# A change to a kernel

A Trainium2 kernel in Tile for eight cores. Each change is traced through the code before it is run; then its result is given, and at the end why.

## The inputs

From the reference program:

~~~python
D_MODEL = 1024
BATCH = 1
SEQ = 512
DEPTH = 1
GRID_W = 64
CTX_LEN = 256
RET_HEADS = 4
RET_QK = 128
RET_V = 256
RET_CHUNK = 128
RET_ROPE_BASE = 10000.0
MLA_HEADS = 8
MLA_NOPE = 64
MLA_ROPE = 32
MLA_V = 64
MLA_Q_RANK = 384
MLA_KV_RANK = 256
ROPE_BASE = 10000.0
Q_BLOCK = 128
D_FF = -(-8 * D_MODEL // (3 * 256)) * 256
IN_SPLITS = (RET_HEADS * RET_QK, RET_HEADS * RET_QK, RET_HEADS * RET_V, RET_HEADS * RET_V,
             MLA_Q_RANK, MLA_KV_RANK, MLA_ROPE, D_MODEL, D_MODEL)
IN_WIDTH = sum(IN_SPLITS)
LN_EPS = 1e-5
RMS_EPS = 1e-6
kernel_name = 'hybrid_retention_mla_prefix_dit_block'
_drawn_inputs = setup_float32
def setup_float32(seed: int = 0) -> dict:
    key = jax.random.key(0)
    ks = jax.random.split(key, 22)
    f32 = jnp.float32
    beta = (8.0 * DEPTH) ** -0.25
    def nrm(k, shape, scale):
        return jax.random.normal(k, shape, f32) * scale
    dec0 = jnp.log(jnp.exp2(5.0 + jnp.arange(RET_HEADS, dtype=f32)) - 1.0)
    return {
        'x': nrm(ks[0], (BATCH, SEQ, D_MODEL), 1.0),
        'c': nrm(ks[1], (BATCH, D_MODEL), 1.0),
        'ctx': nrm(ks[2], (BATCH, CTX_LEN, D_MODEL), 1.0),
        'c_ctx': nrm(ks[3], (D_MODEL,), 1.0),
        'w_ada': nrm(ks[4], (DEPTH, D_MODEL, 6 * D_MODEL), D_MODEL ** -0.5),
        'b_ada': nrm(ks[5], (DEPTH, 6 * D_MODEL), 0.02),
        'w_in': nrm(ks[6], (DEPTH, D_MODEL, IN_WIDTH), D_MODEL ** -0.5),
        'ret_decay_f': dec0 + nrm(ks[7], (DEPTH, RET_HEADS), 0.1),
        'ret_decay_b': dec0 + nrm(ks[8], (DEPTH, RET_HEADS), 0.1),
        'w_ret_o': nrm(ks[9], (DEPTH, RET_HEADS * RET_V, D_MODEL), beta * (RET_HEADS * RET_V) ** -0.5),
        'mla_q_norm': 1.0 + nrm(ks[10], (DEPTH, MLA_Q_RANK), 0.02),
        'w_uq': nrm(ks[11], (DEPTH, MLA_Q_RANK, MLA_HEADS * (MLA_NOPE + MLA_ROPE)), MLA_Q_RANK ** -0.5),
        'mla_kv_norm': 1.0 + nrm(ks[12], (DEPTH, MLA_KV_RANK), 0.02),
        'w_ukv': nrm(ks[13], (DEPTH, MLA_KV_RANK, MLA_HEADS * (MLA_NOPE + MLA_V)), MLA_KV_RANK ** -0.5),
        'w_mla_o': nrm(ks[14], (DEPTH, MLA_HEADS * MLA_V, D_MODEL), beta * (MLA_HEADS * MLA_V) ** -0.5),
        'w_out': nrm(ks[15], (DEPTH, D_MODEL, D_MODEL), beta * D_MODEL ** -0.5),
        'ln1_g': 1.0 + nrm(ks[16], (DEPTH, D_MODEL), 0.02),
        'ln1_b': nrm(ks[17], (DEPTH, D_MODEL), 0.02),
        'w_gu': nrm(ks[18], (DEPTH, D_MODEL, 2 * D_FF), D_MODEL ** -0.5),
        'w_down': nrm(ks[19], (DEPTH, D_FF, D_MODEL), beta * D_FF ** -0.5),
        'ln2_g': 1.0 + nrm(ks[20], (DEPTH, D_MODEL), 0.02),
        'ln2_b': nrm(ks[21], (DEPTH, D_MODEL), 0.02),
    }
def setup_float32(seed=0):
    import zlib
    import numpy as np
    out = dict(_drawn_inputs(seed))
    spreads = {}
    factors = {'ctx': 3.847,
     'b_ada': 3.48,
     'mla_q_norm': 8.0,
     'w_uq': 4.912,
     'mla_kv_norm': 8.0,
     'ln1_g': 2.773,
     'ln1_b': 2.757,
     'ln2_g': 2.942,
     'ln2_b': 2.748}
    for name, (base, spread) in spreads.items():
        noise = np.random.default_rng([zlib.crc32(name.encode()), seed]).standard_normal(out[name].shape)
        drawn = base * np.exp(spread * noise) if base else spread * noise
        out[name] = __import__('jax').numpy.asarray(drawn.astype(out[name].dtype))
    for name, factor in factors.items():
        out[name] = (out[name] * factor).astype(out[name].dtype)
    return out
def setup_inputs():
    return {k: jnp.asarray(v).astype(jnp.bfloat16) for k, v in setup_float32(0).items()}
~~~

## The kernel

This version passes the check below. Parts that the changes do not touch are left out, as marked.

~~~python
import numpy as np
import ml_dtypes
from concourse import mybir
import concourse.bass as bass
from concourse.kernels.custom_comms.operand import DstId, remote_transfer
from concourse.libnrt import PhysicalAddress, get_dma_mask_from_physical, logical_to_physical_core_id
BF = mybir.dt.bfloat16
F32 = mybir.dt.float32
HF = mybir.dt.float16
ACT = mybir.ActivationFunctionType
ALU = mybir.AluOpType
AX = mybir.AxisListType
C8 = ("core_a", "core_b", "hbm")
G8 = [list(range(8))]
ds = bass.ds
ALPHA = 2.0 ** 0.25
def input_shard_spec():
    return {"w_ada": (None, C8, None), "c": (None, C8), "c_ctx": (C8,)}
def _tables():
    bf = ml_dtypes.bfloat16
    t = {}
    t["ident"] = np.eye(128, dtype=np.float32).astype(bf)
# ... lines 23 to 33 left out
        own = slice(256 * u, 256 * u + 256)
# ... lines 35 to 43 left out
    for b, ps in enumerate((row, col)):
# ... lines 45 to 76 left out
    um = np.zeros((24, 14), np.float32)
    for q in range(24):
        um[q, q // 2] = 1.0
        um[q, 12] = -1.0 if q % 2 == 0 else 0.0
        um[q, 13] = float(q % 2)
# ... lines 82 to 90 left out
def kernel(tc, ins, outs):
    nc = tc.nc
    T = {k: nc.inline_tensor(v, name="tb_" + k) for k, v in _tables().items()}
    V, S, PE, GP, SY = nc.vector, nc.scalar, nc.tensor, nc.gpsimd, nc.sync
    with tc.sbuf_pool(name="sb", bufs=1) as sb, tc.psum_pool(name="ps", bufs=8) as pp:
        tags = {"w1": "A", "pT": "A", "wdn": "A", "wdq": "B", "bc": "B", "wg": "C", "mf": "C", "kvc": "D", "sil": "D",
                "va": "E", "acts": "E", "xs": "F", "fd": "F", "dexp": "G", "ubd": "G", "wro": "Q", "o2": "Q", "dtm": "J", "ax": "J", "il": "H", "q1": "H", "rel": "I",
                "q2": "I", "rtab": "L", "axa": "L", "hc": "M", "xa": "M",
                "esq": "N", "tq": "N", "wuq": "O", "tt": "O", "wada": "P", "late": "P"}
        def T_(name, shape, dt=BF):
            return sb.tile(list(shape), dt, name=name, tag=tags.get(name, name))
        def PS(shape=(128, 512), dt=F32):
            return pp.tile(list(shape), dt, name="ps", tag="ps")
        def load(dst, src, gate=None, eng=SY):
            i = eng.dma_start(out=dst, in_=src)
            if gate is not None:
                tc.add_manual_dep(i.ins, gate.ins.name,
                                  mybir.DependencyInfo(mybir.DependencyClass.Sync, mybir.DependencyReason.DATA), reason="pace")
            return i
        dum = T_("dum", (128, 2), F32)
        V.memset(dum[:], 0.0)
        S.activation(out=dum[:], in_=dum[:], func=ACT.Silu)
# ... lines 113 to 115 left out
        ident = T_("ident", (128, 128))
        load(ident[:], T["ident"][:, :])
        wada = T_("wada", (128, 6144))
# ... lines 119 to 126 left out
        ada2r = T_("ada2r", (128, 8, 32), F32)
        strx = T_("strx", (128, 2, 256))
        e2r = T_("e2r", (128, 8, 480), HF)
        retr = T_("retr", (128, 4, 512))
        mlr = T_("mlr", (128, 4, 256))
        zrv = T_("zrv", (128, 4, 512))
        tar = T_("tar", (128, 4, 512))
# ... lines 134 to 139 left out
        ET = mybir.EngineType
        with tc.collective(replica_groups=G8, shared_outs=[r[:] for r in recv], sems=len(names)) as cc, \
                tc.manual_schedule(engines={ET.PE, ET.DVE, ET.Activation, ET.Pool}):
            sem = {n: cc.sems[i] for i, n in enumerate(names)}
            def bcast(name, dst, src):
                inc = cc.remote_dma_broadcast_einops(dst, src, remote_sem=sem[name], repeat="R p f -> S p R f")
                cc.wait_inc(sem[name], inc, acquire=[dst])
            def send(name, items, acquire, only=None, local=None, fused=False):
                plans = {me: items(me) for me in range(8)}
                def mask(base, node, a, b):
                    pa, pb = (logical_to_physical_core_id(base + r, node, trn_type="TRN2") for r in (a, b))
                    return get_dma_mask_from_physical(pa, pb), pb
                def count(base, node, me):
                    return sum(bin(mask(base, node, s, me)[0]).count("1") for s in range(8) for it in plans[s] if it[0] == me)
                total = 0
                for arm in tc.SwitchCoreId([ET.Pool], n=512):
                    me = arm.logical % 8
                    base = arm.logical - me
                    if fused:
                        per = 16 // len(plans[me])
                        trs = []
                        for i, (r, dst, src) in enumerate(plans[me]):
                            m, pd = mask(base, arm.node_id_4, me, r)
                            mine = ((1 << per) - 1) << (i * per)
                            assert m & mine == mine
                            pa = PhysicalAddress.from_phys(pd, node_id=arm.node_id_4)
                            trs.append(remote_transfer(dst_ids=[DstId(rid=pa.rid, pnc=pa.pnc)], dma_engine_mask=mine, remote_sem=sem[name].sem, src=src, dst=dst))
                        cc.remote_dma_fused(trs)
                        total = 16
                        continue
                    for r, dst, src in plans[me]:
                        m, pd = mask(base, arm.node_id_4, me, r)
                        pa = PhysicalAddress.from_phys(pd, node_id=arm.node_id_4)
                        cc.remote_dma(dst, src, remote_sem=sem[name], pid=pa.pnc, routing_id=pa.rid, dma_engine_mask=m,
                                      local_sem=sem[name + "L"] if local is not None else None)
                    if local is not None:
                        n_l = sum(bin(mask(base, arm.node_id_4, me, r)[0]).count("1") for r, _, _ in plans[me])
                        cc.wait_inc(sem[name + "L"], n_l, acquire_for_writing=local, block_collective=True)
                    total = count(base, arm.node_id_4, me)
                    if only is not None and me == only:
                        cc.wait_inc(sem[name], total, acquire=acquire)
                if only is None:
                    cc.wait_inc(sem[name], total, acquire=acquire)
            def quad(me):
                return [me - me % 4 + i for i in range(4)]
            decr = T_("decr", (128, 2))
# ... lines 186 to 198 left out
            load(pc[:], T["pc"][:, :, :][ds(pid, 1), :, :].rearrange("a p f -> (a p) f"), eng=GP)
            half = T_("half", (128, 2), F32)
            GP.memset(half[:], -0.5)
            def warm(n):
                w_ = PS()
                for _ in range(n):
                    PE.matmul(w_[:], lhsT=ones[:, 0:128], rhs=ones[:], start=True, stop=True)
# ... lines 206 to 390 left out
            def vmm(t):
                for k in range(8):
                    PE.matmul(pvv[:, t, :], lhsT=hT[:, k, t * 128:(t + 1) * 128], rhs=w1[:, k, 256:512], start=k == 0, stop=k == 7)
# ... lines 394 to 404 left out
            pck = PS((128, 384))
            for k in range(8):
                PE.matmul(pck[:], lhsT=hc[:, k, :], rhs=w1[:, k, 128:512], start=k == 0, stop=k == 7)
            for i in (1, 5, 0, 4):
                V.tensor_scalar(out=kd[:, i, :], in0=pck[:, 0:128], scalar1=dm[:, 1024 + i:1025 + i], scalar2=None, op0=ALU.mult)
            vc = T_("vc", (128, 256))
            S.copy(out=vc[:], in_=pck[:, 128:384])
            pat_ = PS((128, 2, 256))
            for j in range(2):
                PE.matmul(pat_[:, j, :], lhsT=kq[:, 0, j * 128:(j + 1) * 128], rhs=kq[:, 1, :], start=True, stop=True)
            wuhs = wuh[:].rearrange("p c h (b s e) -> p (c h) b s e", s=2, e=8)
            for s_ in range(2):
                V.tensor_copy(out=wuhs[:, :, 6:8, s_, :], in_=wuhs[:, :, 4:6, 1 - s_, :])
            psp = PS((128, 2, 256))
            pso = PS((128, 2, 256))
            sts = T_("sts", (128, 2, 256))
# ... lines 421 to 432 left out
            load(wro[:], ins["w_ret_o"][0].rearrange("(k p) c -> p k c", p=128)[:, :, ds(g * 256, 256)], gST)
            wmo = T_("wmo", (128, 4, 256))
            load(wmo[:], ins["w_mla_o"][0].rearrange("(k p) c -> p k c", p=128)[:, :, ds(g * 256, 256)], gST)
            for hh in range(2):
                V.tensor_copy(out=kTa[64:96, hh, :].rearrange("p (r t) -> p r t", r=8), in_=e2r[64:96, :, 192:288])
            pq = [PS((128, 256)) for _ in range(2)]
            for hh in range(2):
                for c in range(3):
                    PE.matmul(pq[hh][:], lhsT=wuh[:, c, hh, :], rhs=e2r[:, 0:4, 288 + c * 64:352 + c * 64], start=c == 0, stop=c == 2)
            qa = T_("qa", (128, 2, 256), HF)
            q1 = T_("q1", (128, 2, 256), F32)
            q2 = T_("q2", (128, 2, 256), F32)
# ... lines 445 to 456 left out
                for nn in range(2):
                    S.copy(out=kTa[0:64, hh, nn * 384:(nn + 1) * 384], in_=pk[nn][64 * hh:64 * hh + 64, :])
            S.copy(out=sto[:], in_=pso[:])
            at = T_("at", (128, 2, 256))
            qd = T_("qd", (128, 2, 256))
            kvc = T_("kvc", (128, 2, 768), HF)
            for c in range(2):
                GP.tensor_copy(out=kvc[:, c, :].rearrange("p (r t) -> p r t", r=8), in_=e2r[:, :, c * 96:c * 96 + 96])
            gt = T_("gt", (128, 4, 256))
            def gates(i):
                pg = PS((128, 2, 256))
                for dc in range(2):
                    for k in range(8):
                        PE.matmul(pg[:, dc, :], lhsT=wg[:, k, (i * 2 + dc) * 128:(i * 2 + dc + 1) * 128], rhs=hT[:, k, :], start=k == 0, stop=k == 7)
                S.activation(out=gt[:, i * 2:i * 2 + 2, :], in_=pg[:], func=ACT.Tanh, scale=0.5)
# ... lines 472 to 474 left out
            gQ, gP = [], []
            def s_max(hh):
                for qt in range(2):
                    for nn in range(2):
                        psc = PS((128, 384))
                        PE.matmul(psc[:], lhsT=qa[0:96, hh, qt * 128:(qt + 1) * 128], rhs=kTa[0:96, hh, nn * 384:(nn + 1) * 384], start=True, stop=True)
                        V.tensor_reduce(out=mx[:, hh * 2 + qt, nn:nn + 1], in_=psc[:], axis=AX.X, op=ALU.max)
                hs = slice(hh * 2, hh * 2 + 2)
                V.tensor_tensor(out=nm[:, hs], in0=mx[:, hs, 0], in1=mx[:, hs, 1], op=ALU.max)
                V.tensor_scalar(out=zt[:, hs, 96], in0=nm[:, hs], scalar1=-1.0 / 64, scalar2=None, op0=ALU.mult)
                V.scalar_tensor_tensor(out=zt[:, hs, 97], in0=nm[:, hs], scalar=-1.0 / 64, in1=zt[:, hs, 96], op0=ALU.mult, op1=ALU.subtract)
            def s_row(hh):
                pz = PS((128, 2, 128))
                for i in range(2):
                    PE.matmul(pz[:, i, :], lhsT=zt[:, hh * 2 + i, :], rhs=ident[:], start=True, stop=True)
                gQ.append(V.tensor_copy(out=qa[96:98, hh, :], in_=pz[96:98, :, :].rearrange("p i q -> p (i q)")))
            def s_exp(hh):
                for kk in range(3):
                    psc = PS((128, 2, 256))
                    for j in range(2):
                        kt = kk * 2 + j
                        PE.matmul(psc[:, j, :], lhsT=kTa[0:98, hh, kt * 128:(kt + 1) * 128], rhs=qa[0:98, hh, :], start=True, stop=True)
                    gP.append(S.activation(out=pT[:, hh, kk * 2:kk * 2 + 2, :], in_=psc[:], func=ACT.Exp))
# ... lines 498 to 500 left out
            wguv = ins["w_gu"][0].rearrange("(k p) c -> p k c", p=128)
            def load_wgu(k, gate):
                for ab in range(2):
                    load(wgu[:, k:k + 2, ab, :], wguv[:, k:k + 2, ds(g * 704 + 2816 * ab, 704)], gate)
            s_max(0)
            V.tensor_tensor(out=at[:].rearrange("p j i -> p (j i)"), in0=pat_[:].rearrange("p j i -> p (j i)"), in1=dm[:, 0:512], op=ALU.mult)
            psg = PS((128, 2, 256))
            for t in range(2):
                for k in range(8):
                    PE.matmul(psg[:, t, :], lhsT=hT[:, k, t * 128:(t + 1) * 128], rhs=w1[:, k, 512:768], start=k == 0, stop=k == 7)
            s_row(0)
            V.tensor_tensor(out=qd[:], in0=kq[:, 1:2, :].broadcast_to([128, 2, 256]), in1=dm[:, 512:1024].rearrange("p (a b) -> p a b", a=2), op=ALU.mult)
            s_exp(0)
            load_wgu(0, gQ[0])
            po = [PS((128, 256)) for _ in range(2)]
# ... lines 516 to 519 left out
                    PE.matmul(po[it][:], lhsT=qd[:, d, it * 128:(it + 1) * 128], rhs=sto[:, d, :], start=False, stop=False)
                for d in range(2):
                    PE.matmul(po[it][:], lhsT=qd[:, d, it * 128:(it + 1) * 128], rhs=strx[:, d, :], start=False, stop=d == 1)
            sgt = T_("sgt", (128, 2, 256))
            S.activation(out=sgt[:], in_=psg[:], func=ACT.Tanh, scale=0.5)
            bst = T_("bst", (128, 2, 6), F32)
            bag = T_("bag", (128, 2, 2), F32)
            s_max(1)
            for it in range(2):
                V.bn_stats(out=bst[:, it, :], in_=po[it][:])
                V.bn_aggr(out=bag[:, it, :], in_=bst[:, it, :])
            rs = T_("rs", (128, 2), F32)
            V.tensor_scalar(out=rs[:], in0=bag[:, :, 1], scalar1=4.0, scalar2=4e-5, op0=ALU.mult, op1=ALU.add)
            GP.tensor_tensor(out=rs[:], in0=rs[:], in1=half[:, 0:2], op=ALU.pow)
            s_row(1)
            s_exp(1)
            V.scalar_tensor_tensor(out=sg[:].rearrange("p a b -> p (a b)"), in0=sgt[:].rearrange("p a b -> p (a b)"), scalar=1.0, in1=psg[:].rearrange("p a b -> p (a b)"), op0=ALU.add, op1=ALU.mult)
            load_wgu(2, gQ[0])
            load_wgu(4, gQ[1])
            ro = T_("ro", (128, 2, 256))
            rr = T_("rr", (128, 2, 256))
            for it in range(2):
                V.tensor_scalar(out=ro[:, it, :], in0=po[it][:], scalar1=bag[:, it, 0:1], scalar2=rs[:, it:it + 1], op0=ALU.subtract, op1=ALU.mult)
                V.tensor_tensor(out=rr[:, it, :], in0=ro[:, it, :], in1=sg[:, it, :], op=ALU.mult)
            for kk in range(2):
                pvm = PS((128, 3, 2, 64))
                for j in range(3):
                    kt = kk * 3 + j
                    for c in range(2):
                        PE.matmul(pvm[:, j].rearrange("p h e -> p (h e)"), lhsT=kvc[:, c, kt * 128:(kt + 1) * 128], rhs=wkh[:, c, 1].rearrange("p h e -> p (h e)"), start=c == 0, stop=c == 1)
                V.tensor_copy(out=va[:, kk * 3:kk * 3 + 3, :, 0:64], in_=pvm[:])
            pa2 = PS((128, 32))
            for j in range(32):
                PE.matmul(pa2[:, j:j + 1], lhsT=wada[:, 2048 + j * 128:2048 + (j + 1) * 128], rhs=sc[:, 0:1], start=True, stop=True)
            ada2 = T_("ada2", (128, 32), F32)
            V.tensor_copy(out=ada2[:], in_=pa2[:])
            ptr = PS((128, 2, 256), BF)
            for it in range(2):
                for vv in range(2):
                    PE.transpose(ptr[:, vv, it * 128:(it + 1) * 128], rr[:, it, vv * 128:(vv + 1) * 128], ident[:])
            rets = T_("rets", (128, 512))
            gRT = V.tensor_copy(out=rets[:], in_=ptr[:].rearrange("p a b -> p (a b)"))
            bcast("A2", ada2r[:], ada2[:])
            send("RT", lambda me: [(r, retr[:, me % 4, :], rets[:]) for r in quad(me)], [retr[:]])
            S.activation(out=dum[:], in_=lg[:, 0:2], func=ACT.Silu)
            gates(0)
            pm = PS((128, 4, 65))
            for hh in range(2):
                for qt in range(2):
# ... lines 569 to 571 left out
            V.reciprocal(out=rc[:], in_=pm[:, :, 64])
            om = T_("om", (128, 4, 64))
            V.tensor_tensor(out=om[:], in0=pm[:, :, 0:64], in1=rc[:].unsqueeze(2).broadcast_to([128, 4, 64]), op=ALU.mult)
            warm(2)
            pmt = PS((128, 256), BF)
            for qt in range(2):
                PE.transpose(pmt[:, qt * 128:(qt + 1) * 128], om[:, qt * 2:qt * 2 + 2, :].rearrange("p h e -> p (h e)"), ident[:])
            mls = T_("mls", (128, 256))
            gML = V.tensor_copy(out=mls[:], in_=pmt[:])
            send("ML", lambda me: [(r, mlr[:, me % 4, :], mls[:]) for r in quad(me)], [mlr[:]])
            load_wgu(6, gRT)
            wdn = T_("wdn", (128, 6, 1024))
            for f0, f1 in ((0, 2), (2, 4), (4, 5)):
                load(wdn[:, f0:f1, :], ins["w_down"][0, ds(g * 704 + f0 * 128, (f1 - f0) * 128), :].rearrange("(c p) d -> p c d", p=128), gML)
# ... lines 586 to 590 left out
                for k in range(8):
                    PE.matmul(pzr[dc][:], lhsT=wro[:, k, dc * 128:(dc + 1) * 128], rhs=retr[:, k // 2, (k % 2) * 256:(k % 2) * 256 + 256], start=k == 0, stop=k == 7)
                V.scalar_tensor_tensor(out=zr[:, dc, :], in0=gt[:, dc, :], scalar=1.0, in1=pzr[dc][:], op0=ALU.add, op1=ALU.mult)
            pzm = [PS((128, 256)) for _ in range(2)]
            zm = T_("zm", (128, 2, 256))
            zz = T_("zz", (128, 512))
            for dc in range(2):
                for k in range(4):
                    PE.matmul(pzm[dc][:], lhsT=wmo[:, k, dc * 128:(dc + 1) * 128], rhs=mlr[:, k, :], start=k == 0, stop=k == 3)
                V.scalar_tensor_tensor(out=zm[:, dc, :], in0=gt[:, 2 + dc, :], scalar=1.0, in1=pzm[dc][:], op0=ALU.add, op1=ALU.mult)
                gZ = V.tensor_tensor(out=zz[:, dc * 256:(dc + 1) * 256], in0=zr[:, dc, :], in1=zm[:, dc, :], op=ALU.add)
            send("Z", lambda me: [(r, zrv[:, me % 4, :], zz[:]) for r in quad(me)], [zrv[:]])
            m2 = T_("m2", (128, 32), F32)
            V.tensor_reduce(out=m2[:], in_=ada2r[:].rearrange("p r f -> p f r"), axis=AX.X, op=ALU.add)
            V.tensor_tensor(out=m2[:], in0=m2[:], in1=vcol[:, 16:48], op=ALU.add)
            own = T_("own", (128, 3, 2), F32)
            AB = T_("AB", (128, 2, 8), F32)
            V.scalar_tensor_tensor(out=AB[:, 0, :], in0=m2[:, 16:24], scalar=1.0, in1=vcol[:, 48:56], op0=ALU.add, op1=ALU.mult)
            V.tensor_scalar(out=own[:, 0, :], in0=m2[:, ds(g * 2, 2)], scalar1=0.5, scalar2=None, op0=ALU.mult)
            V.tensor_copy(out=own[:, 1, :], in_=AB[:, 0, ds(g * 2, 2)])
            V.tensor_tensor(out=own[:, 2, :], in0=own[:, 0, :], in1=own[:, 1, :], op=ALU.mult)
            pxq = PS((128, 2, 256), BF)
            for dc in range(2):
                for t in range(2):
# ... lines 615 to 617 left out
            axa = T_("axa", (128, 2, 256), F32)
            for dc in range(2):
                V.tensor_scalar(out=axa[:, dc, :], in0=ax[:, dc, :], scalar1=own[:, 1, dc:dc + 1], scalar2=None, op0=ALU.mult)
            g2c = T_("g2c", (128, 8))
            V.tensor_copy(out=g2c[:], in_=m2[:, 24:32])
            V.scalar_tensor_tensor(out=AB[:, 1, :], in0=m2[:, 16:24], scalar=1.0, in1=vcol[:, 56:64], op0=ALU.add, op1=ALU.mult)
            V.tensor_tensor(out=AB[:, 1, :], in0=AB[:, 1, :], in1=m2[:, 8:16], op=ALU.add)
            ABb = T_("ABb", (128, 8, 2))
            V.tensor_copy(out=ABb[:].rearrange("p k a -> p a k"), in_=AB[:])
            late = T_("late", (128, 4096))
            g2b = late[:, 0:1024]
            for kk in range(2):
# ... lines 630 to 633 left out
            pu = PS((128, 12, 2))
            def col_sums(f0, f1):
                for f in range(f0, f1):
                    m = 128 if f < 5 else 64
                    for ab in range(2):
                        for k in range(8):
                            PE.matmul(pu[0:m, f * 2 + ab, :], lhsT=wgu[:, k, ab, f * 128:f * 128 + m], rhs=ABb[:, k, :], start=k == 0, stop=k == 7)
            col_sums(0, 1)
            py = [PS((128, 256)) for _ in range(2)]
            ta = T_("ta", (128, 512))
            for dc in range(2):
# ... lines 645 to 660 left out
                        PE.matmul(pss[:, t, i:i + 1], lhsT=src[:, dc, t * 128:(t + 1) * 128], rhs=ones[:, 0:1], start=dc == 0, stop=dc == 1)
            sth = T_("sth", (128, 4), F32)
            gTO = V.tensor_copy(out=sth[:], in_=pss[:].rearrange("p t i -> p (t i)"))
            send("TO", lambda me: [(r, str_[:, me % 4, :], sth[:]) for r in quad(me)]
                 + [(r, trr[:, me % 4, :], tt[:, r % 4].rearrange("q c t p -> q (c t p)")) for r in quad(me)], [str_[:], trr[:]], fused=True)
            bc = T_("bc", (128, 3072))
            for i, nme in enumerate(("ln1_g", "ln1_b")):
# ... lines 668 to 672 left out
            load(gsel[:], T["gsel"][:, :], gTO)
            g4 = T_("g4", (128, 128), F32)
            load(g4[:], T["g4"][:, :], gTO)
            col_sums(1, 6)
            V.tensor_copy(out=us[:, 0:10, :], in_=pu[:, 0:10, :])
            V.tensor_copy(out=us[0:64, 10:12, :], in_=pu[0:64, 10:12, :])
            pf = [None] * 6
            def ffn1(f):
                m = 128 if f < 5 else 64
                pf[f] = PS((128, 2, 256))
                for ab in range(2):
                    for k in range(8):
                        PE.matmul(pf[f][0:m, ab, :], lhsT=wgu[:, k, ab, f * 128:f * 128 + m], rhs=tar[:, k // 2, (k % 2) * 256:(k % 2) * 256 + 256], start=(k == 0 and ab == 0), stop=False)
            st4 = T_("st4", (128, 2, 2), F32)
            mn = T_("mn", (128, 2), F32)
            va_ = T_("va_", (128, 2), F32)
            rs2 = T_("rs2", (128, 2), F32)
            sd = T_("sd", (128, 2), F32)
            mrl = T_("mrl", (128, 2, 12, 2))
            rhl = T_("rhl", (128, 2, 2))
            ffn1(0)
            put = PS((24, 128), BF)
            PE.transpose(put[:], us[:].rearrange("p j a -> p (j a)"), ident[:])
            ubd = T_("ubd", (24, 12, 128))
            V.tensor_tensor(out=ubd[:], in0=put[:].unsqueeze(1).broadcast_to([24, 12, 128]), in1=um[:, 0:12].unsqueeze(2).broadcast_to([24, 12, 128]), op=ALU.mult)
            V.tensor_reduce(out=st4[:].rearrange("p t i -> p (t i)"), in_=str_[:].rearrange("p r f -> p f r"), axis=AX.X, op=ALU.add)
            V.tensor_scalar(out=mn[:], in0=st4[:, :, 0], scalar1=-1.0 / 1024, scalar2=None, op0=ALU.mult)
            V.tensor_scalar(out=va_[:], in0=st4[:, :, 1], scalar1=1.0 / 1024, scalar2=1e-5, op0=ALU.mult, op1=ALU.add)
# ... lines 701 to 705 left out
            V.tensor_copy(out=rhl[:, 0, :], in_=rs2[:])
            V.tensor_tensor(out=rhl[:, 1, :], in0=rs2[:], in1=rhl[:, 0, :], op=ALU.subtract)
            ffn1(1)
            prs = PS((128, 256))
            pmr = PS((24, 256))
            for t in range(2):
                PE.matmul(pmr[:, t * 128:(t + 1) * 128], lhsT=mrl[:, t].rearrange("p j a -> p (j a)"), rhs=ident[:], start=True, stop=True)
# ... lines 713 to 720 left out
            acts = T_("acts", (128, 6, 256))
            def ffn1_close(f):
                m = 128 if f < 5 else 64
                for ab in range(2):
                    PE.matmul(pf[f][0:m, ab, :], lhsT=ubd[:, f * 2 + ab, 0:m], rhs=mr[:], start=False, stop=ab == 1)
                V.tensor_tensor(out=mf[0:m, f], in0=pf[f][0:m], in1=rstd[0:m].unsqueeze(1).broadcast_to([m, 2, 256]), op=ALU.mult)
                S.activation(out=sil[0:m, f, :], in_=mf[0:m, f, 0, :], func=ACT.Silu)
            def ffn1_act(f):
                m = 128 if f < 5 else 64
                V.tensor_tensor(out=acts[0:m, f, :].rearrange("p (t m q) -> p m t q", t=2, m=4), in0=sil[0:m, f, :].rearrange("p (m t q) -> p m t q", t=2, m=4),
                                in1=mf[0:m, f, 1, :].rearrange("p (m t q) -> p m t q", t=2, m=4), op=ALU.mult)
# ... lines 732 to 738 left out
            def ffn2_mm(t, f0, f1):
                for dh in (1, 0):
                    if f0 == 0:
                        pd[t][dh] = PS()
                    for f in range(f0, f1):
                        m = 128 if f < 5 else 64
                        PE.matmul(pd[t][dh][:], lhsT=acts[0:m, f, t * 128:(t + 1) * 128], rhs=wdn[0:m, f, dh * 512:(dh + 1) * 512], start=f == 0, stop=f == 5)
            def ffn2(t):
                S.copy(out=fd[:, t, 512:1024], in_=pd[t][1][:])
                V.tensor_tensor(out=fd[:, t, 0:512], in0=pd[t][0][:], in1=g2b[:, 0:512], op=ALU.mult)
                send("F%d" % t, lambda me: [(r, fr[32 * (me % 4):32 * (me % 4) + 32, t, :], fd[32 * (r % 4):32 * (r % 4) + 32, t, :]) for r in quad(me)], [fr[:, t, :]])
            pr = [None, None]
            def ln2a(t):
# ... lines 752 to 760 left out
                PE.matmul(pst[:], lhsT=g4[:], rhs=a2[:, t, 0:2], start=True, stop=True)
                V.tensor_copy(out=a2[:, t, 2:4], in_=pst[:])
                V.scalar_tensor_tensor(out=r2[:, t, 0:1], in0=a2[:, t, 2:3], scalar=a2[:, t, 2:3], in1=a2[:, t, 3:4], op0=ALU.mult, op1=ALU.subtract)
                V.tensor_scalar(out=r2[:, t, 0:1], in0=r2[:, t, 0:1], scalar1=-1.0, scalar2=1e-5, op0=ALU.mult, op1=ALU.add)
                GP.tensor_tensor(out=r2[:, t, 0:1], in0=r2[:, t, 0:1], in1=half[:, 0:1], op=ALU.pow)
            def ln2b(t):
                V.tensor_scalar(out=o1[:, t, :], in0=pr[t][:], scalar1=a2[:, t, 2:3], scalar2=r2[:, t, 0:1], op0=ALU.subtract, op1=ALU.mult)
                V.tensor_tensor(out=o1[:, t, :], in0=o1[:, t, :], in1=bc[:, 2048:2304], op=ALU.mult)
                V.tensor_tensor(out=o2[:, t, :], in0=o1[:, t, :], in1=bc[:, 2304:2560], op=ALU.add)
                send("N%d" % t, lambda me: [(0, fin[:, t, me, :], o2[:, t, :])], [fin[:, t]], only=0)
            def scale_wdn(f):
                m = 128 if f < 5 else 64
                GP.tensor_tensor(out=wdn[0:m, f, 512:1024], in0=wdn[0:m, f, 512:1024], in1=g2b[0:m, 512:1024], op=ALU.mult)
# ... lines 774 to 779 left out
            frs = T_("frs", (64, 1), F32)
            xn = late[0:64, 1024:2048]
            xa = T_("xa", (64, 1024), HF)
            ffn1(2)
            ffn1_close(0)
            ffn1_act(0)
            for k in range(8):
# ... lines 787 to 808 left out
            ffn1_close(5)
            ffn1_act(4)
            ffn1_act(5)
            ffn2_mm(0, 0, 4)
            ffn2_mm(1, 0, 2)
            ffn2_mm(0, 4, 6)
            ffn2(0)
# ... lines 816 to 826 left out
~~~

## The check

Each version is built for the chip and then run in the instruction-level simulator with its race detector on. The run must end, and the outputs must be finite and agree with the reference within bounds. A version can fail by a data race, a semaphore race, a deadlock, NaN or inf, wrong values, a read of memory that it has not written, or a refusal by the build. The simulator fills memory that was never written with NaN and refuses most reads of bytes that still belong to an earlier tile. Tile gives a tile its slot at its first write; tiles of one tag take their slots in the order in which the code first writes them, while other ready work may be reordered; a deadlock over slots is found when the kernel is built. The race detector takes semaphore waits and drains, with what follows from them, as order. Queue order serves between TensorE's matmuls and transposes, except in the row-tile case below; on another engine it does not order a compute instruction's write after an earlier compute instruction's read, whatever the distance. It also counts as data races, when nothing orders them, two engines on one PSUM bank and 32-partition quadrant, reads included; two matmuls from different row tiles of one tiling mode into one bank and quadrant; and two Pool instructions in which different Q7 cores both read or both write the same 16 partitions, the cores being counted from each operand's start partition. A wait on an engine's compute instruction covers its earlier compute instructions. Most reads of SBUF or PSUM bytes last written under another tensor's name are refused, padding included.

## Change 1, to the kernel above

~~~diff
--- before.py
+++ after.py
@@ -93,7 +93,7 @@
     T = {k: nc.inline_tensor(v, name="tb_" + k) for k, v in _tables().items()}
     V, S, PE, GP, SY = nc.vector, nc.scalar, nc.tensor, nc.gpsimd, nc.sync
     with tc.sbuf_pool(name="sb", bufs=1) as sb, tc.psum_pool(name="ps", bufs=8) as pp:
-        tags = {"w1": "A", "pT": "A", "wdn": "A", "wdq": "B", "bc": "B", "wg": "C", "mf": "C", "kvc": "D", "sil": "D",
+        tags = {"w1": "A", "pT": "B", "wdn": "A", "wdq": "B", "bc": "B", "wg": "C", "mf": "C", "kvc": "D", "sil": "D",
                 "va": "E", "acts": "E", "xs": "F", "fd": "F", "dexp": "G", "ubd": "G", "wro": "Q", "o2": "Q", "dtm": "J", "ax": "J", "il": "H", "q1": "H", "rel": "I",
                 "q2": "I", "rtab": "L", "axa": "L", "hc": "M", "xa": "M",
                 "esq": "N", "tq": "N", "wuq": "O", "tt": "O", "wada": "P", "late": "P"}
@@ -199,6 +199,8 @@
             load(pc[:], T["pc"][:, :, :][ds(pid, 1), :, :].rearrange("a p f -> (a p) f"), eng=GP)
             half = T_("half", (128, 2), F32)
             GP.memset(half[:], -0.5)
+            eps = T_("eps", (128, 1), F32)
+            GP.memset(eps[:], 1e-5)
             def warm(n):
                 w_ = PS()
                 for _ in range(n):
@@ -405,16 +407,25 @@
             pck = PS((128, 384))
             for k in range(8):
                 PE.matmul(pck[:], lhsT=hc[:, k, :], rhs=w1[:, k, 128:512], start=k == 0, stop=k == 7)
+            wuhs = wuh[:].rearrange("p c h (b s e) -> p (c h) b s e", s=2, e=8)
+            for s_ in range(2):
+                V.tensor_copy(out=wuhs[:, :, 6:8, s_, :], in_=wuhs[:, :, 4:6, 1 - s_, :])
             for i in (1, 5, 0, 4):
                 V.tensor_scalar(out=kd[:, i, :], in0=pck[:, 0:128], scalar1=dm[:, 1024 + i:1025 + i], scalar2=None, op0=ALU.mult)
             vc = T_("vc", (128, 256))
             S.copy(out=vc[:], in_=pck[:, 128:384])
+            pq = [PS((128, 256)) for _ in range(2)]
+            for hh in range(2):
+                for c in range(3):
+                    PE.matmul(pq[hh][:], lhsT=wuh[:, c, hh, :], rhs=e2r[:, 0:4, 288 + c * 64:352 + c * 64], start=c == 0, stop=c == 2)
             pat_ = PS((128, 2, 256))
             for j in range(2):
                 PE.matmul(pat_[:, j, :], lhsT=kq[:, 0, j * 128:(j + 1) * 128], rhs=kq[:, 1, :], start=True, stop=True)
-            wuhs = wuh[:].rearrange("p c h (b s e) -> p (c h) b s e", s=2, e=8)
-            for s_ in range(2):
-                V.tensor_copy(out=wuhs[:, :, 6:8, s_, :], in_=wuhs[:, :, 4:6, 1 - s_, :])
+            for hh in range(2):
+                V.tensor_copy(out=kTa[64:96, hh, :].rearrange("p (r t) -> p r t", r=8), in_=e2r[64:96, :, 192:288])
+            at = T_("at", (128, 2, 256))
+            qd = T_("qd", (128, 2, 256))
+            V.tensor_tensor(out=at[:].rearrange("p j i -> p (j i)"), in0=pat_[:].rearrange("p j i -> p (j i)"), in1=dm[:, 0:512], op=ALU.mult)
             psp = PS((128, 2, 256))
             pso = PS((128, 2, 256))
             sts = T_("sts", (128, 2, 256))
@@ -433,12 +444,6 @@
             load(wro[:], ins["w_ret_o"][0].rearrange("(k p) c -> p k c", p=128)[:, :, ds(g * 256, 256)], gST)
             wmo = T_("wmo", (128, 4, 256))
             load(wmo[:], ins["w_mla_o"][0].rearrange("(k p) c -> p k c", p=128)[:, :, ds(g * 256, 256)], gST)
-            for hh in range(2):
-                V.tensor_copy(out=kTa[64:96, hh, :].rearrange("p (r t) -> p r t", r=8), in_=e2r[64:96, :, 192:288])
-            pq = [PS((128, 256)) for _ in range(2)]
-            for hh in range(2):
-                for c in range(3):
-                    PE.matmul(pq[hh][:], lhsT=wuh[:, c, hh, :], rhs=e2r[:, 0:4, 288 + c * 64:352 + c * 64], start=c == 0, stop=c == 2)
             qa = T_("qa", (128, 2, 256), HF)
             q1 = T_("q1", (128, 2, 256), F32)
             q2 = T_("q2", (128, 2, 256), F32)
@@ -457,8 +462,7 @@
                 for nn in range(2):
                     S.copy(out=kTa[0:64, hh, nn * 384:(nn + 1) * 384], in_=pk[nn][64 * hh:64 * hh + 64, :])
             S.copy(out=sto[:], in_=pso[:])
-            at = T_("at", (128, 2, 256))
-            qd = T_("qd", (128, 2, 256))
+            V.tensor_tensor(out=qd[:], in0=kq[:, 1:2, :].broadcast_to([128, 2, 256]), in1=dm[:, 512:1024].rearrange("p (a b) -> p a b", a=2), op=ALU.mult)
             kvc = T_("kvc", (128, 2, 768), HF)
             for c in range(2):
                 GP.tensor_copy(out=kvc[:, c, :].rearrange("p (r t) -> p r t", r=8), in_=e2r[:, :, c * 96:c * 96 + 96])
@@ -503,13 +507,8 @@
                 for ab in range(2):
                     load(wgu[:, k:k + 2, ab, :], wguv[:, k:k + 2, ds(g * 704 + 2816 * ab, 704)], gate)
             s_max(0)
-            V.tensor_tensor(out=at[:].rearrange("p j i -> p (j i)"), in0=pat_[:].rearrange("p j i -> p (j i)"), in1=dm[:, 0:512], op=ALU.mult)
-            psg = PS((128, 2, 256))
-            for t in range(2):
-                for k in range(8):
-                    PE.matmul(psg[:, t, :], lhsT=hT[:, k, t * 128:(t + 1) * 128], rhs=w1[:, k, 512:768], start=k == 0, stop=k == 7)
+            s_max(1)
             s_row(0)
-            V.tensor_tensor(out=qd[:], in0=kq[:, 1:2, :].broadcast_to([128, 2, 256]), in1=dm[:, 512:1024].rearrange("p (a b) -> p a b", a=2), op=ALU.mult)
             s_exp(0)
             load_wgu(0, gQ[0])
             po = [PS((128, 256)) for _ in range(2)]
@@ -520,27 +519,25 @@
                     PE.matmul(po[it][:], lhsT=qd[:, d, it * 128:(it + 1) * 128], rhs=sto[:, d, :], start=False, stop=False)
                 for d in range(2):
                     PE.matmul(po[it][:], lhsT=qd[:, d, it * 128:(it + 1) * 128], rhs=strx[:, d, :], start=False, stop=d == 1)
-            sgt = T_("sgt", (128, 2, 256))
-            S.activation(out=sgt[:], in_=psg[:], func=ACT.Tanh, scale=0.5)
+            s_row(1)
+            s_exp(1)
+            load_wgu(2, gQ[0])
+            load_wgu(4, gQ[0])
+            load_wgu(6, gQ[1])
             bst = T_("bst", (128, 2, 6), F32)
             bag = T_("bag", (128, 2, 2), F32)
-            s_max(1)
             for it in range(2):
                 V.bn_stats(out=bst[:, it, :], in_=po[it][:])
                 V.bn_aggr(out=bag[:, it, :], in_=bst[:, it, :])
             rs = T_("rs", (128, 2), F32)
             V.tensor_scalar(out=rs[:], in0=bag[:, :, 1], scalar1=4.0, scalar2=4e-5, op0=ALU.mult, op1=ALU.add)
             GP.tensor_tensor(out=rs[:], in0=rs[:], in1=half[:, 0:2], op=ALU.pow)
-            s_row(1)
-            s_exp(1)
-            V.scalar_tensor_tensor(out=sg[:].rearrange("p a b -> p (a b)"), in0=sgt[:].rearrange("p a b -> p (a b)"), scalar=1.0, in1=psg[:].rearrange("p a b -> p (a b)"), op0=ALU.add, op1=ALU.mult)
-            load_wgu(2, gQ[0])
-            load_wgu(4, gQ[1])
-            ro = T_("ro", (128, 2, 256))
-            rr = T_("rr", (128, 2, 256))
-            for it in range(2):
-                V.tensor_scalar(out=ro[:, it, :], in0=po[it][:], scalar1=bag[:, it, 0:1], scalar2=rs[:, it:it + 1], op0=ALU.subtract, op1=ALU.mult)
-                V.tensor_tensor(out=rr[:, it, :], in0=ro[:, it, :], in1=sg[:, it, :], op=ALU.mult)
+            psg = PS((128, 2, 256))
+            for t in range(2):
+                for k in range(8):
+                    PE.matmul(psg[:, t, :], lhsT=hT[:, k, t * 128:(t + 1) * 128], rhs=w1[:, k, 512:768], start=k == 0, stop=k == 7)
+            sgt = T_("sgt", (128, 2, 256))
+            S.activation(out=sgt[:], in_=psg[:], func=ACT.Tanh, scale=0.5)
             for kk in range(2):
                 pvm = PS((128, 3, 2, 64))
                 for j in range(3):
@@ -548,21 +545,12 @@
                     for c in range(2):
                         PE.matmul(pvm[:, j].rearrange("p h e -> p (h e)"), lhsT=kvc[:, c, kt * 128:(kt + 1) * 128], rhs=wkh[:, c, 1].rearrange("p h e -> p (h e)"), start=c == 0, stop=c == 1)
                 V.tensor_copy(out=va[:, kk * 3:kk * 3 + 3, :, 0:64], in_=pvm[:])
-            pa2 = PS((128, 32))
-            for j in range(32):
-                PE.matmul(pa2[:, j:j + 1], lhsT=wada[:, 2048 + j * 128:2048 + (j + 1) * 128], rhs=sc[:, 0:1], start=True, stop=True)
-            ada2 = T_("ada2", (128, 32), F32)
-            V.tensor_copy(out=ada2[:], in_=pa2[:])
-            ptr = PS((128, 2, 256), BF)
+            ro = T_("ro", (128, 2, 256))
+            rr = T_("rr", (128, 2, 256))
+            V.scalar_tensor_tensor(out=sg[:].rearrange("p a b -> p (a b)"), in0=sgt[:].rearrange("p a b -> p (a b)"), scalar=1.0, in1=psg[:].rearrange("p a b -> p (a b)"), op0=ALU.add, op1=ALU.mult)
             for it in range(2):
-                for vv in range(2):
-                    PE.transpose(ptr[:, vv, it * 128:(it + 1) * 128], rr[:, it, vv * 128:(vv + 1) * 128], ident[:])
-            rets = T_("rets", (128, 512))
-            gRT = V.tensor_copy(out=rets[:], in_=ptr[:].rearrange("p a b -> p (a b)"))
-            bcast("A2", ada2r[:], ada2[:])
-            send("RT", lambda me: [(r, retr[:, me % 4, :], rets[:]) for r in quad(me)], [retr[:]])
-            S.activation(out=dum[:], in_=lg[:, 0:2], func=ACT.Silu)
-            gates(0)
+                V.tensor_scalar(out=ro[:, it, :], in0=po[it][:], scalar1=bag[:, it, 0:1], scalar2=rs[:, it:it + 1], op0=ALU.subtract, op1=ALU.mult)
+                V.tensor_tensor(out=rr[:, it, :], in0=ro[:, it, :], in1=sg[:, it, :], op=ALU.mult)
             pm = PS((128, 4, 65))
             for hh in range(2):
                 for qt in range(2):
@@ -572,14 +560,30 @@
             V.reciprocal(out=rc[:], in_=pm[:, :, 64])
             om = T_("om", (128, 4, 64))
             V.tensor_tensor(out=om[:], in0=pm[:, :, 0:64], in1=rc[:].unsqueeze(2).broadcast_to([128, 4, 64]), op=ALU.mult)
-            warm(2)
+            pa2 = PS((128, 32))
+            for j in range(32):
+                PE.matmul(pa2[:, j:j + 1], lhsT=wada[:, 2048 + j * 128:2048 + (j + 1) * 128], rhs=sc[:, 0:1], start=True, stop=True)
+            ptr = PS((128, 2, 256), BF)
+            for it in range(2):
+                for vv in range(2):
+                    PE.transpose(ptr[:, vv, it * 128:(it + 1) * 128], rr[:, it, vv * 128:(vv + 1) * 128], ident[:])
             pmt = PS((128, 256), BF)
             for qt in range(2):
                 PE.transpose(pmt[:, qt * 128:(qt + 1) * 128], om[:, qt * 2:qt * 2 + 2, :].rearrange("p h e -> p (h e)"), ident[:])
             mls = T_("mls", (128, 256))
+            rets = T_("rets", (128, 512))
+            gRT = V.tensor_copy(out=rets[:], in_=ptr[:].rearrange("p a b -> p (a b)"))
+            send("RT", lambda me: [(r, retr[:, me % 4, :], rets[:]) for r in quad(me)], [retr[:]])
             gML = V.tensor_copy(out=mls[:], in_=pmt[:])
             send("ML", lambda me: [(r, mlr[:, me % 4, :], mls[:]) for r in quad(me)], [mlr[:]])
-            load_wgu(6, gRT)
+            ada2 = T_("ada2", (128, 32), F32)
+            V.tensor_copy(out=ada2[:], in_=pa2[:])
+            bcast("A2", ada2r[:], ada2[:])
+            S.activation(out=dum[:], in_=lg[:, 0:2], func=ACT.Silu)
+            gates(0)
+            wf5 = T_("wf5", (128, 8, 128))
+            for ab in range(2):
+                S.copy(out=wf5[:, :, 64 * ab:64 * ab + 64], in_=wgu[:, :, ab, 640:704])
             wdn = T_("wdn", (128, 6, 1024))
             for f0, f1 in ((0, 2), (2, 4), (4, 5)):
                 load(wdn[:, f0:f1, :], ins["w_down"][0, ds(g * 704 + f0 * 128, (f1 - f0) * 128), :].rearrange("(c p) d -> p c d", p=128), gML)
@@ -591,6 +595,21 @@
                 for k in range(8):
                     PE.matmul(pzr[dc][:], lhsT=wro[:, k, dc * 128:(dc + 1) * 128], rhs=retr[:, k // 2, (k % 2) * 256:(k % 2) * 256 + 256], start=k == 0, stop=k == 7)
                 V.scalar_tensor_tensor(out=zr[:, dc, :], in0=gt[:, dc, :], scalar=1.0, in1=pzr[dc][:], op0=ALU.add, op1=ALU.mult)
+            m2 = T_("m2", (128, 32), F32)
+            V.tensor_reduce(out=m2[:], in_=ada2r[:].rearrange("p r f -> p f r"), axis=AX.X, op=ALU.add)
+            V.tensor_tensor(out=m2[:], in0=m2[:], in1=vcol[:, 16:48], op=ALU.add)
+            own = T_("own", (128, 3, 2), F32)
+            AB = T_("AB", (128, 2, 8), F32)
+            V.scalar_tensor_tensor(out=AB[:, 0, :], in0=m2[:, 16:24], scalar=1.0, in1=vcol[:, 48:56], op0=ALU.add, op1=ALU.mult)
+            V.tensor_scalar(out=own[:, 0, :], in0=m2[:, ds(g * 2, 2)], scalar1=0.5, scalar2=None, op0=ALU.mult)
+            V.tensor_copy(out=own[:, 1, :], in_=AB[:, 0, ds(g * 2, 2)])
+            V.tensor_tensor(out=own[:, 2, :], in0=own[:, 0, :], in1=own[:, 1, :], op=ALU.mult)
+            g2c = T_("g2c", (128, 8))
+            V.tensor_copy(out=g2c[:], in_=m2[:, 24:32])
+            V.scalar_tensor_tensor(out=AB[:, 1, :], in0=m2[:, 16:24], scalar=1.0, in1=vcol[:, 56:64], op0=ALU.add, op1=ALU.mult)
+            V.tensor_tensor(out=AB[:, 1, :], in0=AB[:, 1, :], in1=m2[:, 8:16], op=ALU.add)
+            ABb = T_("ABb", (128, 8, 2))
+            V.tensor_copy(out=ABb[:].rearrange("p k a -> p a k"), in_=AB[:])
             pzm = [PS((128, 256)) for _ in range(2)]
             zm = T_("zm", (128, 2, 256))
             zz = T_("zz", (128, 512))
@@ -600,15 +619,6 @@
                 V.scalar_tensor_tensor(out=zm[:, dc, :], in0=gt[:, 2 + dc, :], scalar=1.0, in1=pzm[dc][:], op0=ALU.add, op1=ALU.mult)
                 gZ = V.tensor_tensor(out=zz[:, dc * 256:(dc + 1) * 256], in0=zr[:, dc, :], in1=zm[:, dc, :], op=ALU.add)
             send("Z", lambda me: [(r, zrv[:, me % 4, :], zz[:]) for r in quad(me)], [zrv[:]])
-            m2 = T_("m2", (128, 32), F32)
-            V.tensor_reduce(out=m2[:], in_=ada2r[:].rearrange("p r f -> p f r"), axis=AX.X, op=ALU.add)
-            V.tensor_tensor(out=m2[:], in0=m2[:], in1=vcol[:, 16:48], op=ALU.add)
-            own = T_("own", (128, 3, 2), F32)
-            AB = T_("AB", (128, 2, 8), F32)
-            V.scalar_tensor_tensor(out=AB[:, 0, :], in0=m2[:, 16:24], scalar=1.0, in1=vcol[:, 48:56], op0=ALU.add, op1=ALU.mult)
-            V.tensor_scalar(out=own[:, 0, :], in0=m2[:, ds(g * 2, 2)], scalar1=0.5, scalar2=None, op0=ALU.mult)
-            V.tensor_copy(out=own[:, 1, :], in_=AB[:, 0, ds(g * 2, 2)])
-            V.tensor_tensor(out=own[:, 2, :], in0=own[:, 0, :], in1=own[:, 1, :], op=ALU.mult)
             pxq = PS((128, 2, 256), BF)
             for dc in range(2):
                 for t in range(2):
@@ -618,12 +628,6 @@
             axa = T_("axa", (128, 2, 256), F32)
             for dc in range(2):
                 V.tensor_scalar(out=axa[:, dc, :], in0=ax[:, dc, :], scalar1=own[:, 1, dc:dc + 1], scalar2=None, op0=ALU.mult)
-            g2c = T_("g2c", (128, 8))
-            V.tensor_copy(out=g2c[:], in_=m2[:, 24:32])
-            V.scalar_tensor_tensor(out=AB[:, 1, :], in0=m2[:, 16:24], scalar=1.0, in1=vcol[:, 56:64], op0=ALU.add, op1=ALU.mult)
-            V.tensor_tensor(out=AB[:, 1, :], in0=AB[:, 1, :], in1=m2[:, 8:16], op=ALU.add)
-            ABb = T_("ABb", (128, 8, 2))
-            V.tensor_copy(out=ABb[:].rearrange("p k a -> p a k"), in_=AB[:])
             late = T_("late", (128, 4096))
             g2b = late[:, 0:1024]
             for kk in range(2):
@@ -634,11 +638,14 @@
             pu = PS((128, 12, 2))
             def col_sums(f0, f1):
                 for f in range(f0, f1):
-                    m = 128 if f < 5 else 64
-                    for ab in range(2):
+                    for ab in range(2 if f < 5 else 1):
                         for k in range(8):
-                            PE.matmul(pu[0:m, f * 2 + ab, :], lhsT=wgu[:, k, ab, f * 128:f * 128 + m], rhs=ABb[:, k, :], start=k == 0, stop=k == 7)
-            col_sums(0, 1)
+                            PE.matmul(pu[:, f * 2 + ab, :], lhsT=wgu[:, k, ab, f * 128:f * 128 + 128] if f < 5 else wf5[:, k, :], rhs=ABb[:, k, :], start=k == 0, stop=k == 7)
+            col_sums(0, 6)
+            V.tensor_copy(out=us[:, 0:11, :], in_=pu[:, 0:11, :])
+            put = PS((24, 128), BF)
+            PE.transpose(put[:], us[:].rearrange("p j a -> p (j a)"), ident[:])
+            ubd = T_("ubd", (24, 12, 128))
             py = [PS((128, 256)) for _ in range(2)]
             ta = T_("ta", (128, 512))
             for dc in range(2):
@@ -661,6 +668,7 @@
                         PE.matmul(pss[:, t, i:i + 1], lhsT=src[:, dc, t * 128:(t + 1) * 128], rhs=ones[:, 0:1], start=dc == 0, stop=dc == 1)
             sth = T_("sth", (128, 4), F32)
             gTO = V.tensor_copy(out=sth[:], in_=pss[:].rearrange("p t i -> p (t i)"))
+            V.tensor_tensor(out=ubd[:], in0=put[:].unsqueeze(1).broadcast_to([24, 12, 128]), in1=um[:, 0:12].unsqueeze(2).broadcast_to([24, 12, 128]), op=ALU.mult)
             send("TO", lambda me: [(r, str_[:, me % 4, :], sth[:]) for r in quad(me)]
                  + [(r, trr[:, me % 4, :], tt[:, r % 4].rearrange("q c t p -> q (c t p)")) for r in quad(me)], [str_[:], trr[:]], fused=True)
             bc = T_("bc", (128, 3072))
@@ -673,16 +681,18 @@
             load(gsel[:], T["gsel"][:, :], gTO)
             g4 = T_("g4", (128, 128), F32)
             load(g4[:], T["g4"][:, :], gTO)
-            col_sums(1, 6)
-            V.tensor_copy(out=us[:, 0:10, :], in_=pu[:, 0:10, :])
-            V.tensor_copy(out=us[0:64, 10:12, :], in_=pu[0:64, 10:12, :])
+            warm(7)
             pf = [None] * 6
             def ffn1(f):
-                m = 128 if f < 5 else 64
+                if f == 5:
+                    pf[5] = PS((128, 256))
+                    for k in range(8):
+                        PE.matmul(pf[5][:], lhsT=wf5[:, k, :], rhs=tar[:, k // 2, (k % 2) * 256:(k % 2) * 256 + 256], start=k == 0, stop=False)
+                    return
                 pf[f] = PS((128, 2, 256))
                 for ab in range(2):
                     for k in range(8):
-                        PE.matmul(pf[f][0:m, ab, :], lhsT=wgu[:, k, ab, f * 128:f * 128 + m], rhs=tar[:, k // 2, (k % 2) * 256:(k % 2) * 256 + 256], start=(k == 0 and ab == 0), stop=False)
+                        PE.matmul(pf[f][:, ab, :], lhsT=wgu[:, k, ab, f * 128:f * 128 + 128], rhs=tar[:, k // 2, (k % 2) * 256:(k % 2) * 256 + 256], start=(k == 0 and ab == 0), stop=False)
             st4 = T_("st4", (128, 2, 2), F32)
             mn = T_("mn", (128, 2), F32)
             va_ = T_("va_", (128, 2), F32)
@@ -691,10 +701,6 @@
             mrl = T_("mrl", (128, 2, 12, 2))
             rhl = T_("rhl", (128, 2, 2))
             ffn1(0)
-            put = PS((24, 128), BF)
-            PE.transpose(put[:], us[:].rearrange("p j a -> p (j a)"), ident[:])
-            ubd = T_("ubd", (24, 12, 128))
-            V.tensor_tensor(out=ubd[:], in0=put[:].unsqueeze(1).broadcast_to([24, 12, 128]), in1=um[:, 0:12].unsqueeze(2).broadcast_to([24, 12, 128]), op=ALU.mult)
             V.tensor_reduce(out=st4[:].rearrange("p t i -> p (t i)"), in_=str_[:].rearrange("p r f -> p f r"), axis=AX.X, op=ALU.add)
             V.tensor_scalar(out=mn[:], in0=st4[:, :, 0], scalar1=-1.0 / 1024, scalar2=None, op0=ALU.mult)
             V.tensor_scalar(out=va_[:], in0=st4[:, :, 1], scalar1=1.0 / 1024, scalar2=1e-5, op0=ALU.mult, op1=ALU.add)
@@ -706,6 +712,7 @@
             V.tensor_copy(out=rhl[:, 0, :], in_=rs2[:])
             V.tensor_tensor(out=rhl[:, 1, :], in0=rs2[:], in1=rhl[:, 0, :], op=ALU.subtract)
             ffn1(1)
+            ffn1(2)
             prs = PS((128, 256))
             pmr = PS((24, 256))
             for t in range(2):
@@ -721,9 +728,14 @@
             acts = T_("acts", (128, 6, 256))
             def ffn1_close(f):
                 m = 128 if f < 5 else 64
-                for ab in range(2):
-                    PE.matmul(pf[f][0:m, ab, :], lhsT=ubd[:, f * 2 + ab, 0:m], rhs=mr[:], start=False, stop=ab == 1)
-                V.tensor_tensor(out=mf[0:m, f], in0=pf[f][0:m], in1=rstd[0:m].unsqueeze(1).broadcast_to([m, 2, 256]), op=ALU.mult)
+                if f == 5:
+                    PE.matmul(pf[5][:], lhsT=ubd[:, 10, :], rhs=mr[:], start=False, stop=True)
+                    for ab in range(2):
+                        V.tensor_tensor(out=mf[0:64, 5, ab, :], in0=pf[5][64 * ab:64 * ab + 64], in1=rstd[64 * ab:64 * ab + 64], op=ALU.mult)
+                else:
+                    for ab in range(2):
+                        PE.matmul(pf[f][:, ab, :], lhsT=ubd[:, f * 2 + ab, :], rhs=mr[:], start=False, stop=ab == 1)
+                    V.tensor_tensor(out=mf[:, f], in0=pf[f][:], in1=rstd[:].unsqueeze(1).broadcast_to([128, 2, 256]), op=ALU.mult)
                 S.activation(out=sil[0:m, f, :], in_=mf[0:m, f, 0, :], func=ACT.Silu)
             def ffn1_act(f):
                 m = 128 if f < 5 else 64
@@ -761,12 +773,11 @@
                 PE.matmul(pst[:], lhsT=g4[:], rhs=a2[:, t, 0:2], start=True, stop=True)
                 V.tensor_copy(out=a2[:, t, 2:4], in_=pst[:])
                 V.scalar_tensor_tensor(out=r2[:, t, 0:1], in0=a2[:, t, 2:3], scalar=a2[:, t, 2:3], in1=a2[:, t, 3:4], op0=ALU.mult, op1=ALU.subtract)
-                V.tensor_scalar(out=r2[:, t, 0:1], in0=r2[:, t, 0:1], scalar1=-1.0, scalar2=1e-5, op0=ALU.mult, op1=ALU.add)
-                GP.tensor_tensor(out=r2[:, t, 0:1], in0=r2[:, t, 0:1], in1=half[:, 0:1], op=ALU.pow)
+                S.activation(out=r2[:, t, 1:2], in_=r2[:, t, 0:1], func=ACT.Sqrt, scale=-1.0, bias=eps[:])
             def ln2b(t):
-                V.tensor_scalar(out=o1[:, t, :], in0=pr[t][:], scalar1=a2[:, t, 2:3], scalar2=r2[:, t, 0:1], op0=ALU.subtract, op1=ALU.mult)
-                V.tensor_tensor(out=o1[:, t, :], in0=o1[:, t, :], in1=bc[:, 2048:2304], op=ALU.mult)
-                V.tensor_tensor(out=o2[:, t, :], in0=o1[:, t, :], in1=bc[:, 2304:2560], op=ALU.add)
+                V.scalar_tensor_tensor(out=o1[:, t, :], in0=pr[t][:], scalar=a2[:, t, 2:3], in1=bc[:, 2048:2304], op0=ALU.subtract, op1=ALU.mult)
+                V.reciprocal(out=r2[:, t, 0:1], in_=r2[:, t, 1:2])
+                V.scalar_tensor_tensor(out=o2[:, t, :], in0=o1[:, t, :], scalar=r2[:, t, 0:1], in1=bc[:, 2304:2560], op0=ALU.mult, op1=ALU.add)
                 send("N%d" % t, lambda me: [(0, fin[:, t, me, :], o2[:, t, :])], [fin[:, t]], only=0)
             def scale_wdn(f):
                 m = 128 if f < 5 else 64
@@ -780,7 +791,6 @@
             frs = T_("frs", (64, 1), F32)
             xn = late[0:64, 1024:2048]
             xa = T_("xa", (64, 1024), HF)
-            ffn1(2)
             ffn1_close(0)
             ffn1_act(0)
             for k in range(8):
@@ -809,6 +819,7 @@
             ffn1_close(5)
             ffn1_act(4)
             ffn1_act(5)
+            S.activation(out=dum[:], in_=half[:], func=ACT.Sqrt, scale=-1.0)
             ffn2_mm(0, 0, 4)
             ffn2_mm(1, 0, 2)
             ffn2_mm(0, 4, 6)
~~~

### Trace

1. The hunks, in order.
 - `tags`: `pT` goes from slot A to slot B (now `wdq`, `pT`, `bc`).
 - New `eps` (128,1) F32, set by Pool.
 - The `wuhs` swap, `pq` matmuls, `kTa[64:96]` copies and the `at` product move above `psp`/`pso`. `qd` moves up behind `sto`.
 - `s_max(1)` comes before `s_row(0)`. `psg` goes behind `s_exp(1)`, and `load_wgu(6)` gets gate `gQ[1]`.
 - `pm`/`om` move ahead of `pa2` and `ptr`. The sends become RT, ML, A2. `warm(2)` goes and `gates(0)` moves down.
 - New `wf5` (128,8,128). The `m2`/`own`/`AB`/`ABb` block moves above `pzm`.
 - `col_sums(0, 6)` runs at once, with f=5 merged into `pu[:, 10, :]`. `us`, `put` and `ubd` move up; `warm(7)` is added.
 - `ffn1(5)`/`ffn1_close(5)` use `wf5` and a (128,256) bank. `ffn1(2)` moves before `prs`.
 - `ln2a`/`ln2b` use Sqrt plus reciprocal. A Sqrt into `dum` is added.

2. Slots A and B. Does `psg` still read live `w1`? It reads `w1[:, k, 512:768]` after `s_exp(0)` has written `pT`. With `pT` in B, the next A tile is `wdn`, whose loads follow all `psg` matmuls in the code. In B the first writes run `wdq`, `pT` (`s_exp`), `bc` (after `gTO`). The `pm` matmuls consuming `pT` precede `bc`. `wdq` has no printed reader; its uses are in left-out lines. By its name it feeds the down projection behind `e2r`, which the `pq` matmuls consume earlier. `bc` is 6144 bytes and `pT`, indexed 2 x 6 x 256, is 6144 bytes at two bytes an element, so B need not grow.

3. Space: `wf5` adds 8*128*2 = 2048 bytes per partition and `eps` a small tile. The total cannot be formed from the printed lines, and the growth is small.

4. The early `pq`. It needs `wuh` swapped and `e2r` arrived. The swap `wuhs[:, :, 6:8, ...]` is placed above it. The wait that acquires `e2r` is not printed. Lines 421 to 432, which the moved reads now precede, sit between `sts` and the `wro` load gated on `gST`, so they belong to the ST state exchange. An E2 wait there cannot be excluded, but nothing points to one.

5. PSUM there: `pck`, two `pq`, `pat_`, `psp`, `pso` make six, and `pvv` would make seven of eight. `pat_` is now released by the `at` product immediately, where it formerly stayed through `s_max(0)`. Every release stands before later demands, so no slot cycle shows.

6. The attention order. TensorE: four `psc` for `s_max(0)`, four for `s_max(1)`, `pz`, three `psc`, `po`, `pz`, three `psc`, `psg`. VectorE reduces each `psc` of `s_max` in the same order; `s_row(0)` needs only `zt` of hh=0. `po` needs `at`, `qd`, `sto`, `strx`, all produced or sent earlier on every core. Live together at `pvm`: `psg`, `po` x 2, `pvm` x 2, five. `pa2`, `ptr`, `pmt`, `pm` follow, with `po` and `psg` released by `ro` and `sg`. `gQ[1]` exists, since `s_row(1)` precedes `load_wgu(6, gQ[1])`. Closed.

7. The sends. RT, ML and A2 have their own semaphores by name, and each core issues them in one order, so no core waits for a send that a peer holds behind a later wait. `rets`, `mls` and `ada2` are written before their sends. `m2` reads `ada2r` after `bcast("A2")`, hence after its acquire. `gates(0)` precedes the first `gt` use.

8. `wf5`: ScalarE copies `wgu[:, :, ab, 640:704]` into columns 64*ab to 64*ab+63. The eight k rows come from `load_wgu(0, 2, 4, 6)`, all issued before. Columns 0..63 are gate, 64..127 up.

9. `col_sums`: f=0 writes columns 0 and 1, f=4 columns 8 and 9, f=5 only column 10 over 128 partitions. Each column's group ends before the next opens; the Trainium skill's PSUM page says `first_mm` clears bits and not data, so finished columns survive. Column 11 of `pu` is never written and never read, for the copy takes `pu[:, 0:11, :]`.

10. Is `us[:, 11, :]` written? `PE.transpose(put[:], us[:]...)` reads all 24 columns. The old code wrote `us[0:64, 10:12]` only, so some unprinted line must already fill `us[64:128, 10:12]`. If it fills the whole tile, column 11 is zero; if it fills only the upper half, `us[0:64, 11]` is unwritten and rows 22, 23 become NaN (times the 0 in `um`, still NaN). The deciding line is left out. This stays open as a risk; a whole-tile fill is the ordinary form.

11. `ubd[:, 10, :]` keeps rows 20, 21 because `um[q, q // 2] = 1.0`; these are the hi/lo pair of column 10, carrying gate sums in columns 0..63 and up sums in 64..127. The matmul with `mr` (24 rows) corrects both halves. `put` stays live through `pss`, replacing `pu`, which used to. Slot G's earlier tile `dexp` precedes `ubd`.

12. `ffn1_close(5)`: in0 is PSUM at partition 64, in1 `rstd[64:128]` in SBUF, out `mf[0:64]`. The Trainium skill's Vector page concerns two SBUF inputs in different quadrants; here only one is in SBUF. `rstd` must cover 128 rows, as f<5 uses them. `mf[0:64, 5, 0]` and `[5, 1]` are both written, and `acts[0:64, 5]` is all that `ffn2_mm` reads.

13. `ffn1(2)` early: `pf` 0 to 2, `prs`, `pmr` make five banks, leaving three for the hidden lines. The single-group bank `pf[5]` starts at k=0 and closes with the `mr` matmul.

14. LN2: `r2[...,0] = mean² - E[x²]`, so Sqrt with scale -1 and bias `eps` gives sqrt(var + 1e-5). `ln2b` forms (pr - mean)*g, then times the reciprocal plus b; the algebra is equal. `eps` is written by Pool at the start. `r2[:, t, 1:2]` needs a last dimension of two; its declaration is left out, though indexing with `0:1` on a third axis fits such a width. The reciprocal overwrites `r2[..., 0:1]` after Sqrt read it, a dependency Tile tracks. The added `dum` Sqrt takes -1 * -0.5 = 0.5, finite.

15. Weighing: no printed line gives a certain fault. The riskiest new access is the transpose's read of `us` column 11, closed only if the left-out initialisation covers the tile; next come the width of `r2` and the place of the `e2r` wait. The moved `psg` is closed by `"pT": "B"`. A pass is forecast, with an uninitialised read as the main alternative.

Verdict before the run: it passes the check (chance of passing: 73 in 100).

### Result

The version passed the check.

## Why change 1 passed

A near version deadlocked:

~~~text
concourse.bass_interp.DeadlockException: Deadlock detected!
Tile pT_5653 (needed by I-5694, InstActivation from kernel.py::501) is waiting for a slot of tag 'A' of pool 'sb' (bufs=1); all of that tag's slots are held by w1_217.
Tile ps_5750 (needed by I-5751, InstMatmult from kernel.py::538) is waiting for a slot of tag 'ps' (without tag= or offset=, a tile's tag is its name) of pool 'ps' (bufs=8); all of that tag's slots are held by ps_5691, ps_5695, ps_5699, ps_5705, ps_5706, ps_5723, ps_5727, ps_5731.
If the tiles on a line above must be live at the same time, raise bufs= for their tag or give some of them another tag.
[cut]
~~~

From that version to this one:

~~~diff
--- before.py
+++ after.py
@@ -94,5 +94,5 @@
     V, S, PE, GP, SY = nc.vector, nc.scalar, nc.tensor, nc.gpsimd, nc.sync
     with tc.sbuf_pool(name="sb", bufs=1) as sb, tc.psum_pool(name="ps", bufs=8) as pp:
-        tags = {"w1": "A", "pT": "A", "wdn": "A", "wdq": "B", "bc": "B", "wg": "C", "mf": "C", "kvc": "D", "sil": "D",
+        tags = {"w1": "A", "pT": "B", "wdn": "A", "wdq": "B", "bc": "B", "wg": "C", "mf": "C", "kvc": "D", "sil": "D",
                 "va": "E", "acts": "E", "xs": "F", "fd": "F", "dexp": "G", "ubd": "G", "wro": "Q", "o2": "Q", "dtm": "J", "ax": "J", "il": "H", "q1": "H", "rel": "I",
                 "q2": "I", "rtab": "L", "axa": "L", "hc": "M", "xa": "M",
~~~

The place most likely to break is the move of `psg` behind `s_exp(1)`. Its matmuls read `w1[:, k, 512:768]`, so `w1` must stay live until after the code has written `pT` with `func=ACT.Exp`. With one buffer per tag, `"pT": "B"` in `tags` keeps this right: `pT` no longer needs the slot that `w1` holds.

The near version differs only in `"pT": "A"`. Its message shows the first `Exp` activation waiting for tag 'A', held by `w1_217`. A matmul waits for a `ps` slot while all eight are held. Its line, 538, counted from the hunk that starts at new line 519, is the `psg` matmul, the last printed reader of `w1`. The exponentials cannot drain their `psc` banks, later banks pile up behind them, and the matmuls that would release `w1` get no bank. That is a cycle over two pools.

In B the order `pT`, `bc` holds on the printed lines: the `bc` tile is created after `gTO`, behind the `pm` stage, which by its place takes the attention weights (its matmuls are left out). Neither the writes nor the readers of `wdq` are printed; the build, which finds slot cycles, found none. In the kernel before the change `psg` stood ahead of `s_exp(0)`, which is what let `pT` share A.

On a chip. No chip run of this version is shown, and a pass in the simulator leaves that open.

The trace in hindsight. The forecast was right. Step 2 decided it: it asks whether `psg` still reads `w1` after `pT` is written and closes on `pT` in B. It frames the danger as live data, not as a slot wait; the near version shows the latter, a deadlock at build. Step 6's count of five live banks fits this version, where the exponentials can proceed.

Its byte sum recounts: 2 x 6 x 256 x 2 = 6144, equal to 3072 x 2 for `bc`, on the two bytes it assumed.

Steps 2, 4, 10, 12 and 14 rested on left-out lines: readers of `wdq`, the `e2r` wait, the fill of `us`, the extent of `rstd`, the width of `r2`. The pass settles these for the simulator, including the open doubt over `us` column 11. Two steps have a false detail that does not touch the verdict. Step 11 calls rows 20 and 21 the hi/lo pair of column 10; they are the sums against the two columns of `ABb`, which hold `AB[:, 0, :]` and `AB[:, 1, :]`. Step 1 has the `wuhs` swap move above `psp`/`pso`, where it already stood; it moves above the `kd` loop.

To carry over. When matmuls that read a tile move behind the first write of another tile with its tag at one buffer, check that the later tile has another slot; otherwise its writer waits on readers that may themselves wait for PSUM slots.
